# A change to a kernel

A Trainium2 kernel in raw Bass. Each change is traced through the code before it is run; then its result is given, and at the end why.

## The inputs

From the reference program:

~~~python
D_MODEL = 1024
BATCH = 1
SEQ = 4096
DEPTH = 1
DEC_BATCH = 1
DEC_SEQ = 64
PAST_LEN = 4096
CHUNK = 64
RET_HEADS = 4
RET_DK = D_MODEL // 8
RET_DV = D_MODEL // 8
RET_WIDTH = RET_HEADS * RET_DV
ATT_HEAD_DIM = 64
ATT_Q_HEADS = (D_MODEL // 2) // ATT_HEAD_DIM
ATT_KV_HEADS = 2
ATT_GROUP = ATT_Q_HEADS // ATT_KV_HEADS
ATT_WIDTH = ATT_Q_HEADS * ATT_HEAD_DIM
WINDOW = 128
MIX_WIDTH = RET_WIDTH + ATT_WIDTH
IN_WIDTH = (2 * RET_HEADS * RET_DK + RET_HEADS * RET_DV + RET_WIDTH
            + ATT_WIDTH + 2 * ATT_KV_HEADS * ATT_HEAD_DIM + ATT_WIDTH)
ROPE_BASE = 10000.0
NORM_EPS = 1e-6
GN_EPS = 1e-5
kernel_name = "hymba_retention_swa_sink_stream_step"
_drawn_inputs = setup_inputs
def setup_inputs(seed: int = 0) -> dict:
    key = jax.random.key(seed)
    ks = jax.random.split(key, 16)
    f = jnp.float32
    D = D_MODEL
    x_prompt = jax.random.normal(ks[0], (BATCH, SEQ, D), f)
    x_sample = jax.random.normal(ks[1], (DEC_BATCH, DEC_SEQ, D), f)
    c_prompt = jax.random.normal(ks[2], (BATCH, D), f)
    c_sample = jax.random.normal(ks[3], (DEC_BATCH, D), f)
    state_ret = 0.5 * jax.random.normal(ks[4], (DEPTH, DEC_BATCH, RET_HEADS, RET_DK, RET_DV), f)
    cache_k = jax.random.normal(ks[5], (DEPTH, DEC_BATCH, WINDOW, ATT_KV_HEADS, ATT_HEAD_DIM), f)
    cache_v = jax.random.normal(ks[6], (DEPTH, DEC_BATCH, WINDOW, ATT_KV_HEADS, ATT_HEAD_DIM), f)
    norm_g = 1.0 + 0.02 * jax.random.normal(ks[7], (DEPTH, D), f)
    w_ada = 0.5 * jax.random.normal(ks[8], (DEPTH, D, 3 * D), f) * D ** -0.5
    b_ada = 0.01 * jax.random.normal(ks[9], (DEPTH, 3 * D), f)
    w_in = jax.random.normal(ks[10], (DEPTH, D, IN_WIDTH), f) * D ** -0.5
    sink = 0.5 * jax.random.normal(ks[11], (DEPTH, ATT_Q_HEADS), f)
    w_out = jax.random.normal(ks[12], (DEPTH, MIX_WIDTH, D), f) * MIX_WIDTH ** -0.5
    final_g = 1.0 + 0.02 * jax.random.normal(ks[13], (D,), f)
    return {"x_prompt": x_prompt, "x_sample": x_sample, "c_prompt": c_prompt, "c_sample": c_sample,
            "state_ret": state_ret, "cache_k": cache_k, "cache_v": cache_v,
            "norm_g": norm_g, "w_ada": w_ada, "b_ada": b_ada, "w_in": w_in, "sink": sink,
            "w_out": w_out, "final_g": final_g}
def setup_inputs(seed=0):
    import zlib
    import numpy as np
    out = dict(_drawn_inputs(seed))
    spreads = {}
    factors = {'sink': 38.765, 'final_g': 7.524}
    for name, (base, spread) in spreads.items():
        noise = np.random.default_rng([zlib.crc32(name.encode()), seed]).standard_normal(out[name].shape)
        drawn = base * np.exp(spread * noise) if base else spread * noise
        out[name] = __import__('jax').numpy.asarray(drawn.astype(out[name].dtype))
    for name, factor in factors.items():
        out[name] = (out[name] * factor).astype(out[name].dtype)
    return out
~~~

## The kernel

This version passes the check below. Parts that the changes do not touch are left out, as marked.

~~~python
from contextlib import ExitStack
import concourse.bass as bass
from concourse import mybir
F32 = mybir.dt.float32
F32R = mybir.dt.float32r
ALU = mybir.AluOpType
ACT = mybir.ActivationFunctionType
P = 128
D = 1024
KC = D // P
SEQ = 4096
NT = SEQ // P
SAMPLE = NT
HALF = P // 2
COLS = 512
# ... lines 16 to 21 left out
KV = 256
# ... lines 23 to 27 left out
def build_program(nc, x_prompt, x_sample, c_prompt, c_sample, state_ret, cache_k, cache_v, norm_g, w_ada,
# ... lines 29 to 33 left out
    with ctx:
        def sb(name, shape, dt=F32, where=ctx):
            return where.enter_context(nc.sbuf_tensor(name, shape, dt))
        def sem(name):
            return ctx.enter_context(nc.semaphore(name))
        wh = sb("wh", [P, 4, KC, COLS], F32R)
        wl = sb("wl", [P, 4, KC, COLS], F32R)
        hf = sb("hf", [P, KC, P])
        hh0 = sb("hh0", [P, KC, P], F32R)
        hl0 = sb("hl0", [P, KC, P], F32R)
# ... lines 44 to 93 left out
        wkvh = sb("wkvh", [P, KC, KV], F32R)
        wkvl = sb("wkvl", [P, KC, KV], F32R)
        s_row = sb("s_row", [P, 2, 4, 2 * P])
        p_in = sb("p_in", [P, 2, 4, 2 * P])
        aqk_row = sb("aqk_row", [P, 4, 160])
# ... lines 99 to 103 left out
        v_rows = [sb(f"v_row{u}", [P, P]) for u in range(2)]
        v_prev = sb("v_prev", [P, P])
        a_gates = [sb(f"a_gate{u}", [P, COLS]) for u in range(2)]
        g_t = sb("g_t", [P, 4, 4, 32])
        yr_in = sb("yr_in", [P, COLS])
        yr_f = sb("yr_f", [P, 4, P])
        o_part = yr_f[:, :, :].rearrange("p k r -> p (k r)")
        yh = sb("yh", [P, KC, P], F32R)
        yl = sb("yl", [P, KC, P], F32R)
        out_gate = sb("out_gate", [P, D])
        fin_g = sb("fin_g", [P, D])
# ... lines 115 to 123 left out
        sink_exp = tiny_b[:, 32:40]
        row_sum = tiny_b[:, 40:48]
        den = tiny_b[:, 48:56]
        rden = tiny_b[:, 56:64]
        xts = [xt0, xt1]
        hhs, hls = [hh0, hh1], [hl0, hl1]
        stages = [stage01[:, 0], stage01[:, 1], stage23[:, 0], stage23[:, 1]]
        bank = [ctx.enter_context(nc.psum_tensor(f"bank{i}", [P, COLS], F32)) for i in range(8)]
        za0, za1, xb0, xb1, qs_b, ky_b, out_b, upd_b = bank
        swap = xb1
        x_banks = (xb0, xb1), (out_b, upd_b)
        qv_b, kg_b, out0_b, out1_b = bank[0:4]
        s_banks = bank[4:8]
        c_loaded, mod_loaded, tab_loaded, state_loaded = (sem(n) for n in ("c_loaded", "mod_loaded", "tab_loaded", "state_loaded"))
        stage_loaded = [sem(f"stage{n}_loaded") for n in range(4)]
        c_tanh, c_ready, const_set, ada_used, mod_rows_out, mod_transposed, mod_ready = (
            sem(n) for n in ("c_tanh", "c_ready", "const_set", "ada_used", "mod_rows_out",
                             "mod_transposed", "mod_ready"))
        w_hi_done, w_lo_done, gate_rows, gate_stored, b_rows_loaded = (
            sem(n) for n in ("w_hi_done", "w_lo_done", "gate_rows", "gate_stored", "b_rows_loaded"))
        x_loaded, rope_loaded, h_stored, yr_stored = (sem(n) for n in ("x_loaded", "rope_loaded", "h_stored", "yr_stored"))
        ssq_done, rstd_mean, rstd_done, xn_done, x_transposed, h_done, hi_done, lo_done = (
            sem(n) for n in ("ssq_done", "rstd_mean", "rstd_done", "xn_done", "x_transposed", "h_done", "hi_done", "lo_done"))
        za_ready = sem("za_ready")
        zq_read, q_done, qt_done, zk_read, k_done, k_transposed, kt_done = (
            sem(n) for n in ("zq_read", "q_done", "qt_done", "zk_read", "k_done", "k_transposed", "kt_done"))
        q_mul, k_mul = sem("q_mul"), sem("k_mul")
        vdec_done, v_done, rg_tanh, rg_done, s_ready, st_done, out_ready, upd_ready, state_done = (
            sem(n) for n in ("vdec_done", "v_done", "rg_tanh", "rg_done", "s_ready", "st_done", "out_ready",
                             "upd_ready", "state_done"))
# ... lines 154 to 161 stand in the diff
        b_set, b_split, bh_hi, zb_ready = (sem(n) for n in ("b_set", "b_split", "bh_hi", "zb_ready"))
        kv_done, aq_done, qk_turned, qk_hi, qk_lo, v_shifted, old_turned = (
            sem(n) for n in ("kv_done", "aq_done", "qk_turned", "qk_hi", "qk_lo", "v_shifted", "old_turned"))
        aqk_stored, aqk_loaded, g_stored, g_loaded = (
            sem(n) for n in ("aqk_stored", "aqk_loaded", "g_stored", "g_loaded"))
        p_stored = [sem(f"p{half}_stored") for half in range(2)]
        p_loaded = [sem(f"p{half}_loaded") for half in range(2)]
        sb_ready, s_masked, bias_done, sarg_done, exp_done, pt_done, pv_ready = (
            sem(n) for n in ("sb_ready", "s_masked", "bias_done", "sarg_done", "exp_done", "pt_done", "pv_ready"))
        ag_tanh, ag_done, den_done, rden_done, gate_scaled, gate_turned, ya_done, ya_hi, ya_lo = (
            sem(n) for n in ("ag_tanh", "ag_done", "den_done", "rden_done", "gate_scaled", "gate_turned", "ya_done",
                             "ya_hi", "ya_lo"))
        yr_turned = sem("yr_turned")
# ... lines 175 to 177 left out
        yr_hi, yr_split, o0_ready, o1_ready, o0_read, o1_read, x0_added, x1_added = (
            sem(n) for n in ("yr_hi", "yr_split", "o0_ready", "o1_ready", "o0_read", "o1_read", "x0_added", "x1_added"))
        fsq0_done, fsq_done, fsum_done, fmean_done, frstd_done, fin_done = (
            sem(n) for n in ("fsq0_done", "fsq_done", "fsum_done", "fmean_done", "frstd_done", "fin_done"))
        block = ctx.enter_context(nc.Block())
        def wait(eng, s, value):
            if not (isinstance(value, int) and value <= 0):
                eng.wait_ge(s, value)
        def phase_a_over(eng):
            eng.wait_ge(yr_done, SAMPLE + 1)
            eng.wait_ge(yr_stored, 16 * (SAMPLE + 1))
            eng.wait_ge(state_out, 32)
# ... lines 190 to 195 left out
        pieces = [("ada", w_ada_k[:, k, 0:2 * D]) for k in range(KC)]
# ... lines 197 to 199 left out
        N_EARLY = len(pieces)
# ... lines 201 to 226 left out
        def load_piece(eng, n):
            before = [m for m in range(n) if slot_of[m] == slot_of[n]]
            if before:
                wait_piece_used(eng, before[-1])
            if isinstance(pieces[n][1], list):
                for g, src in enumerate(pieces[n][1]):
                    eng.dma_start(stage_view(n)[g * HD:(g + 1) * HD], src).then_inc(stage_loaded[slot_of[n]], 16)
            else:
                eng.dma_start(stage_view(n), pieces[n][1]).then_inc(stage_loaded[slot_of[n]], 16)
# ... lines 236 to 254 left out
        B_KV, B_Q, B_GATE, B_OUT, B_OUT_LATE = N_EARLY, N_EARLY + 1, N_EARLY + 3, N_EARLY + 5, N_EARLY + 7
        def phase_tiles(eng, slot, last, lead=1):
# ... lines 257 to 261 left out
            for t in range(NT - 2, last + 1):
                slot(t // 2, t % 2)
        def key_rows(rows):
            return aqk_row[rows, :, P:P + 32]
        def by_blocks(ap):
# ... lines 267 to 272 stand in the diff
            return isinstance(i, int)
        def pe_turns(i, t):
            return static(i) and t in (0, SAMPLE)
        @block.sync
        def _(sp):
            for c, src in enumerate((c_prompt, c_sample)):
                sp.dma_start(c_in[:, c, :], src.rearrange("b (p k) -> (b p) k", k=KC)).then_inc(c_loaded, 16)
# ... lines 280 to 298 left out
            def load_blocks(dst, src, loaded):
                for j in range(4):
                    sp.dma_start(dst[32 * j:32 * (j + 1), :].rearrange("r (k i c) -> r k i c", i=4, c=32),
                                 src.rearrange("(i r) (k j c) -> r k i j c", r=32, j=4, c=32)[:, :, :, j, :]
                                 ).then_inc(loaded, 16)
            def slot(i, u):
# ... lines 305 to 358 left out
                if static(i) and t == 1:
                    sp.wait_ge(gate_rows, 1)
                    for j in range(2):
                        sp.dma_start(gate_dram[:, j * COLS:(j + 1) * COLS], bias_rows[32 * j:32 * j + 2, :]
                                     ).then_inc(gate_stored, 16)
                    for n in range(B_KV, B_Q + 1):
                        load_piece(sp, n)
                if static(i) and t == NT - 2:
                    load_piece(sp, B_Q + 1)
                if static(i) and t == SAMPLE:
                    sp.wait_ge(state_done, NT)
                    sp.dma_start(ret_prompt.rearrange("h k v -> k h v"), heads(state[:, :])).then_inc(state_out, 16)
                    for n in range(B_OUT, B_OUT_LATE):
                        load_piece(sp, n)
# ... lines 373 to 413 stand in the diff
                                 ).then_inc(newer_loaded, 16)
                    sp.wait_ge(v_shifted, t - 1)
                    sp.dma_start(v_rows[u][0:HALF, :], cache_v[HALF:P, :]).then_inc(newer_loaded, 16)
                if mid:
# ... lines 418 to 455 stand in the diff
                        for b in range(4):
                            sp.dma_start(old_keys[32 * b:32 * (b + 1), 2 * 32 * again:2 * 32 * (again + 1)]
                                         .rearrange("r (i c) -> r i c", i=2),
                                         cache_k[0:HALF, :].rearrange("(i r) (b c) -> r i b c", r=32, b=4)[:, :, b, :]
                                         ).then_inc(cache_loaded, 16)
                if static(i) and t == SAMPLE + 1:
                    sp.wait_ge(pv_ready, 2 * (t - 1))
                    for again in range(2):
                        sp.dma_start(v_prev[HALF * again:HALF * (again + 1), :], cache_v[0:HALF, :]).then_inc(older_v_loaded, 16)
            phase_tiles(sp, slot_b, SAMPLE + 3, lead=2)
            sp.wait_ge(kv_out, 64)
# ... lines 467 to 470 left out
        def _(pool):
# ... lines 472 to 484 left out
            def slot(i, u):
# ... lines 486 to 494 left out
                if static(i) and t == NT - 2:
                    pool.wait_ge(xn_done, NT)
                    nc.gpsimd.memset(xt0[0:HALF, :], 0.0).then_inc(b_set, 1)
# ... lines 498 to 504 stand in the diff
            def slot_b(i, u):
                t = 2 * i + u
                if not static(i) or t >= 3:
                    wait(pool, fsq_done, t - 2)
                    wait(pool, fin_done, t - 3)
# ... lines 510 to 523 left out
        def _(act):
# ... lines 525 to 533 left out
            def modulate(i, u, sample=False, chunks=range(KC)):
# ... lines 535 to 544 left out
                for k in chunks:
# ... lines 546 to 549 left out
                    src = b[:, at + lo:at + P]
                    last = nc.scalar.activation(hf[:, k, lo:P], src, ACT.Identity, bias=h_shift[:, k, c:c + 1],
                                                scale=h_scale[:, k, c:c + 1])
                last.then_inc(h_done, 1)
            def split_hb(i, u):
                t = 2 * i + u
# ... lines 556 to 563 stand in the diff
                back = not static(i) or t >= 1
                nxt = (i + (u + 1) // 2, (u + 1) % 2)
                if not static(i) or t + 1 <= SAMPLE:
                    square(*nxt)
# ... lines 568 to 584 left out
                if front:
                    if pe_turns(i, t):
                        wait(act, k_transposed, 2 if t else 1)
                        wait(act, s_ready, t)
                        nc.scalar.activation(k_t[:, :], ky_b[:, :], ACT.Copy).then_inc(kt_done, 1)
# ... lines 590 to 593 left out
            split_hi(act, FIRST_W)
            act.wait_ge(mod_ready, 1)
            modulate(0, 0, chunks=range(KC // 2))
# ... lines 597 to 603 stand in the diff
                wait(act, bias_done, n)
                wait(act, pv_ready, 2 * t)
                for j in range(4):
                    h = 4 * half + j
                    nc.scalar.activation(s_row[:, half].rearrange("p b (j s c) -> p b j s c", j=4, s=2)[:, :, j, :, :],
                                         p_in[:, half, j, :].rearrange("p (s b c) -> p b s c", s=2, b=4), ACT.Exp,
# ... lines 610 to 613 left out
            def slot_b(i, u):
                t = 2 * i + u
                front = not static(i) or t <= SAMPLE
                mid = not static(i) or 1 <= t <= SAMPLE + 1
                back = not static(i) or 2 <= t <= SAMPLE + 2
                prev = (i + (u - 1) // 2, (u + 1) % 2)
# ... lines 620 to 626 left out
                def aq_rows_out():
                    wait(act, zb_ready, 3 * t + 2)
                    for g in range(2):
                        last = nc.scalar.activation(aqk_row[:, 2 * g:2 * g + 2, 0:P].rearrange("p e (j c) -> p e j c", j=4),
                                                    by_blocks(qv_b[:, g * KV:(g + 1) * KV]), ACT.Copy)
                    last.then_inc(aq_done, 1)
                if not static(i) or t >= 3:
                    xr = xts[1 - u]
                    wait(act, x0_added, t - 2)
                    wait(act, fsum_done, t - 3)
                    nc.scalar.activation(out0_b[:, :], xr[:, 0:COLS], ACT.Square, scale=D ** -0.5, accum_out=ssq[:, 0:1]).then_inc(fsq0_done, 1)
                    wait(act, x1_added, t - 2)
                    wait(act, fsq0_done, t - 2)
# ... lines 640 to 651 stand in the diff
                    kv_rows_out()
# ... lines 653 to 667 stand in the diff
                        split_hi(act, n)
                if front:
                    wait(act, qk_turned, t + 1)
                    wait(act, sb_ready, 2 * t)
                    nc.scalar.activation(aq_h[:, :, :].rearrange("p j (i r) -> p j i r", i=4),
                                         aqk_f[:, :, 0:4, :].rearrange("p i j r -> p j i r"), ACT.Copy)
# ... lines 674 to 676 left out
                    nc.scalar.activation(ak_h[:, u, :].rearrange("p (i r) -> p i r", i=4), aqk_f[:, :, 4, :],
                                         ACT.Copy).then_inc(qk_hi, 1)
            phase_tiles(act, slot_b, SAMPLE + 3, lead=2)
        @block.vector
        def _(dve):
# ... lines 682 to 698 left out
            def split_h(i, u):
# ... lines 700 to 702 left out
                V.tensor_copy(hhs[u][:, :, :], hf[:, :, :]).then_inc(hi_done, 1)
                wait(dve, hi_done, t + 1)
                V.tensor_tensor(hls[u][:, :, :], hf[:, :, :], hhs[u][:, :, :].bitcast(F32), ALU.subtract).then_inc(lo_done, 1)
# ... lines 706 to 712 stand in the diff
                cos = rope[:, 0:64].unsqueeze(1).to_broadcast([P, 2 * RH, 64])
                V.tensor_tensor(swap[:, :].rearrange("p (h e d) -> p h e d", h=RH, e=2), z4[:, :, ::-1, :], sin,
# ... lines 715 to 719 left out
            def slot(i, u):
                t = 2 * i + u
                front = not static(i) or t <= SAMPLE
                back = not static(i) or t >= 1
                nxt = (i + (u + 1) // 2, (u + 1) % 2)
# ... lines 725 to 749 left out
                if back:
# ... lines 751 to 759 left out
                    for h in range(RH):
                        cols = slice(h * DK, (h + 1) * DK)
                        last = V.scalar_tensor_tensor(st[:, cols], st[:, cols], GAMMA[h] ** P, upd_b[:, cols], ALU.mult, ALU.add)
# ... lines 763 to 819 left out
                if static(i) and t == 1:
                    dve.wait_ge(ada_used, KC + 4)
                    dve.wait_ge(b_rows_loaded, 32)
                    for j in range(2):
                        rows = slice(32 * j, 32 * j + 2)
                        last = V.tensor_tensor(bias_rows[rows, :], xb0[rows, :], bias_rows[rows, :], ALU.add)
# ... lines 826 to 832 left out
            for j in range(4):
                dst = (h_shift if j < 2 else h_scale)[:, 4 * (j % 2):4 * (j % 2) + 4, :]
                bias = b_col[:, 4 * j:4 * j + 4].unsqueeze(2).to_broadcast([P, 4, 2])
                last = V.tensor_tensor(dst, turned[:, :, 32 * j:32 * j + 2], bias, ALU.add)
# ... lines 837 to 842 left out
            for k in range(KC // 2, KC):
                last = V.tensor_scalar(hf[:, k, :], xb1[:, (k % 4) * P:(k % 4 + 1) * P], h_scale[:, k, 0:1],
                                       h_shift[:, k, 0:1], ALU.mult, ALU.add)
            last.then_inc(h_first, 1)
            dve.wait_ge(h_first, 1)
            split_h(0, 0)
# ... lines 849 to 855 stand in the diff
                wait(dve, sb_ready, n)
                wait(dve, pt_done, n - 2)
# ... lines 858 to 860 left out
                for j in range(4):
                    h = 4 * half + j
                    src = s_banks[2 * half + j % 2][:, (j // 2) * 2 * P:(j // 2 + 1) * 2 * P]
# ... lines 864 to 872 left out
                V.tensor_tensor(sink_arg[:, hs], s_bias[:, hs], neg_sink[:, hs], ALU.subtract).then_inc(sarg_done, 1)
            def turn_p(i, u, half):
                t = 2 * i + u
                wait(dve, p_loaded[half], 16 * (t + 1))
                V.transpose(s_row[:, half].rearrange("p b n -> p (b n)"),
                            p_in[:, half].rearrange("p b n -> p (b n)")).then_inc(pt_done, 1)
            def split_yr(i, u):
                t = 2 * i + u
                wait(dve, yr_loaded, 4 * 16 * (t + 1))
                wait(dve, x1_added, t - 1)
# ... lines 883 to 892 stand in the diff
                mid = not static(i) or 1 <= t <= SAMPLE + 1
                back = not static(i) or 2 <= t <= SAMPLE + 2
                prev = (i + (u - 1) // 2, (u + 1) % 2)
# ... lines 896 to 902 stand in the diff
                    wait(dve, pv_ready, 2 * (t - 1))
                    wait(dve, gate_turned, t - 1)
                    V.tensor_tensor(ya, qv_b[:, :].rearrange("p (j i r) -> p j i r", j=4, i=4), ya, ALU.mult).then_inc(ya_done, 1)
                if mid:
                    mask_max(*prev, 0)
                    mask_max(*prev, 1)
# ... lines 909 to 922 stand in the diff
                    V.tensor_tensor(den, row_sum, sink_exp, ALU.add).then_inc(den_done, 1)
                    wait(dve, den_done, t)
                    V.reciprocal(rden, den).then_inc(rden_done, 1)
                    wait(dve, rden_done, t)
                    wait(dve, ag_done, t)
                    for b in range(4):
                        ag = heads(a_gates[1 - u][:, b * P:(b + 1) * P], 4)
# ... lines 930 to 936 stand in the diff
                        ag = heads(a_gates[u][:, b * P:(b + 1) * P], 4)
                        z = by_blocks(ag_bank(i, t)[:, (b // 2) * KV:(b // 2 + 1) * KV])[:, b % 2]
# ... lines 939 to 951 stand in the diff
                if static(i) and t == NT - 1:
                    dve.wait_ge(cache_loaded, 8 * 16)
                    V.transpose(old_keys_t, old_keys).then_inc(old_turned, 1)
                if front:
                    wait(dve, aqk_loaded, 16 * (t + 1))
                    wait(dve, qk_hi, t)
                    wait(dve, qk_lo, t)
                    V.transpose(aqk_f[:, :, :, :].rearrange("p i j r -> p (i j r)"),
                                aqk_row[:, :, :].rearrange("p b n -> p (b n)")).then_inc(qk_turned, 1)
                    wait(dve, qk_hi, t + 1)
                    V.tensor_tensor(aq_l[:, :, :].rearrange("p j (i r) -> p j i r", i=4),
                                    aqk_f[:, :, 0:4, :].rearrange("p i j r -> p j i r"),
                                    aq_h[:, :, :].rearrange("p j (i r) -> p j i r", i=4).bitcast(F32), ALU.subtract)
                    if static(i) and t == SAMPLE:
                        dve.wait_ge(old_turned, 1)
                        V.tensor_tensor(ak_l[:, 1 - u, :], old_keys_t, ak_h[:, 1 - u, :].bitcast(F32), ALU.subtract)
# ... lines 968 to 976 stand in the diff
                    wait(dve, yr_split, t - 1)
                    V.tensor_tensor(o_part, out0_b[:, :], out_gate[:, 0:COLS], ALU.mult).then_inc(o0_read, 1)
# ... lines 979 to 984 stand in the diff
                    wait(dve, o1_read, t - 1)
                    V.tensor_tensor(xr[:, COLS:D], xr[:, COLS:D], o_part, ALU.add).then_inc(x1_added, 1)
            phase_tiles(dve, slot_b, SAMPLE + 3, lead=2)
        @block.tensor
        def _(pe):
            mm = nc.tensor.matmul
            def dense(out, xh, xl, weights, part=(0, 1, 2), chunks=range(KC), first=True, last=True):
                w_hi, w_lo = weights
                passes = [(xh, w_hi), (xh, w_lo), (xl, w_hi)]
                for n in part:
                    a, b = passes[n]
                    for k in chunks:
                        ins = mm(out, a[:, k, :], b[:, k, :], start=first and n == part[0] and k == chunks[0],
                                 stop=last and n == part[-1] and k == chunks[-1])
                return ins
            def group(g):
                return wh[:, g], wl[:, g]
# ... lines 1002 to 1020 left out
            def dense_first(out, g):
# ... lines 1022 to 1028 left out
                return dense(out, hh0, hl0, group(g), part=(1,), first=False)
            def dense_kv(i, u):
                t = 2 * i + u
                wait(pe, b_split, t + 1)
                if static(i) and t == 0:
                    pe.wait_ge(w_lo_done, split_no[B_KV] + 1)
# ... lines 1035 to 1041 stand in the diff
                back = not static(i) or t >= 1
                first = static(i) and t == 0
                h_hi, h_lo = hhs[u], hls[u]
                if front:
                    if first:
                        dense_first(za0[:, :], 0).then_inc(za_ready, 1)
                    else:
                        wait(pe, lo_done, t + 1)
                        wait(pe, v_done, t)
                        dense(za0[:, :], h_hi, h_lo, group(0)).then_inc(za_ready, 1)
# ... lines 1052 to 1100 left out
                if front:
                    wait(pe, zk_read, t + 1)
                    early, late = ((0, 2), (1,)) if first else ((0, 1), (2,))
# ... lines 1104 to 1126 left out
            def scores(i, u):
                t = 2 * i + u
                if static(i) and t == 0:
                    pe.wait_ge(b_set, 2)
                wait(pe, qk_hi, t + 1)
                wait(pe, qk_lo, t + 1)
                for half in range(2):
                    wait(pe, s_masked, 2 * (t - 1) + half + 1)
                    for jl in range(2):
                        for n, (q, k) in enumerate(((aq_h, ak_h), (aq_h, ak_l), (aq_l, ak_h))):
                            for g in range(2):
                                rows = slice(g * HD, (g + 1) * HD)
                                last = mm(s_banks[2 * half + g][:, jl * 2 * P:(jl + 1) * 2 * P], q[rows, 2 * half + jl, :],
                                          k[rows, :, :], start=n == 0, stop=n == 2, tile_position=(g * HD, 0))
                    last.then_inc(sb_ready, 1)
            def weigh(i, u):
                t = 2 * i + u
                if static(i) and t == SAMPLE:
                    pe.wait_ge(older_v_loaded, 32)
                    pe.wait_ge(newer_loaded, 32)
                else:
                    wait(pe, v_shifted, t)
                wait(pe, kv_done, t + 1)
                for half in range(2):
                    wait(pe, pt_done, 2 * t + half + 1)
                    p_t = s_row[:, half].rearrange("p i (l g s r) -> p l i g s r", l=2, g=2, s=2)
                    for s in range(2):
                        for g in range(2):
                            cols = slice(g * HD, (g + 1) * HD)
                            v = v_rows[u][:, cols] if s == u else v_prev[:, cols]
                            last = mm(qv_b[cols, half * 2 * P:(half + 1) * 2 * P], v, p_t[:, :, :, g, s, :],
                                      start=s == 0, stop=s == 1, tile_position=(0, g * HD))
                    last.then_inc(pv_ready, 1)
            def slot_b(i, u):
                t = 2 * i + u
                front = not static(i) or 1 <= t <= SAMPLE
# ... lines 1163 to 1192 stand in the diff
                    weigh(*prev)
            phase_tiles(pe, slot_b, SAMPLE + 2, lead=2)
# ... lines 1195 to 1248 left out
~~~

## The check

Each version is built for the chip and then run in the instruction-level simulator with its race detector on. The run must end, and the outputs must be finite and agree with the reference within bounds. A version can fail by a data race, a semaphore race, a deadlock, NaN or inf, wrong values, a read of memory that it has not written, or a refusal by the build. The simulator fills memory that was never written with NaN and refuses most reads of bytes that still belong to an earlier tile. The race detector takes semaphore waits and drains, with what follows from them, as order. Queue order serves between TensorE's matmuls and transposes, except in the row-tile case below; on another engine it does not order a compute instruction's write after an earlier compute instruction's read, whatever the distance. It also counts as data races, when nothing orders them, two engines on one PSUM bank and 32-partition quadrant, reads included; two matmuls from different row tiles of one tiling mode into one bank and quadrant; and two Pool instructions in which different Q7 cores both read or both write the same 16 partitions, the cores being counted from each operand's start partition. A wait on an engine's compute instruction covers its earlier compute instructions. Most reads of SBUF or PSUM bytes last written under another tensor's name are refused, padding included.

## Change 1, to the kernel above

~~~diff
--- before.py
+++ after.py
@@ -154,8 +154,8 @@
         gn_stat_done, gn_mv_done, gn_var_done, gn_rstd_done, gn_done, yr_done = (
             sem(n) for n in ("gn_stat_done", "gn_mv_done", "gn_var_done", "gn_rstd_done", "gn_done", "yr_done"))
         state_out, wide_set, h_first = sem("state_out"), sem("wide_set"), sem("h_first")
-        fixed_loaded, hb_loaded, yr_loaded, cache_loaded, newer_loaded, older_v_loaded, kv_out = (
-            sem(n) for n in ("fixed_loaded", "hb_loaded", "yr_loaded", "cache_loaded", "newer_loaded",
+        fixed_loaded, out_tab_loaded, hb_loaded, yr_loaded, cache_loaded, newer_loaded, older_v_loaded, kv_out = (
+            sem(n) for n in ("fixed_loaded", "out_tab_loaded", "hb_loaded", "yr_loaded", "cache_loaded", "newer_loaded",
                              "older_v_loaded", "kv_out"))
         xb_loaded = [sem(f"xb{u}_loaded") for u in range(2)]
         y_stored = [sem(f"y{u}_stored") for u in range(2)]
@@ -267,6 +267,10 @@
             return ap.rearrange("p (j e c) -> p e j c", j=4, e=2)
         def blocked(ap):
             return ap.rearrange("p (e j c) -> p e j c", e=2, j=4)
+        def h_of(i, t):
+            return (yh, yl) if static(i) and t == 1 else (hh0, hl0)
+        def y_of(i, t):
+            return (hh0, hl0) if static(i) and t == SAMPLE else (yh, yl)
         def ag_bank(i, t):
             return out0_b if static(i) and t == 0 else kg_b
         def static(i):
@@ -373,41 +377,53 @@
             phase_tiles(sp, slot, SAMPLE + 1)
             sp.wait_ge(state_done, NT + 1)
             sp.dma_start(ret_sample.rearrange("h k v -> k h v"), heads(state_s[:, :])).then_inc(state_out, 16)
-            for n in range(B_OUT_LATE, len(pieces)):
-                load_piece(sp, n)
+            def store_blocks(dst, src, stored):
+                for i in range(4):
+                    sp.dma_start(dst.rearrange("(b r) (i n) -> r b i n", r=32, i=4)[:, :, i, :],
+                                 src[32 * i:32 * (i + 1)]).then_inc(stored, 16)
+            def aqk_out(i, u):
+                t = 2 * i + u
+                wait(sp, kv_done, t + 1)
+                wait(sp, aq_done, t + 1)
+                if static(i) and t == SAMPLE:
+                    sp.wait_ge(newer_loaded, 32)
+                store_blocks(aqk_dram[t], aqk_row, aqk_stored)
+                if static(i) and t in (NT - 1, SAMPLE):
+                    k_new, v_new = (k_prompt, v_prompt) if t == NT - 1 else (k_sample, v_sample)
+                    sp.dma_start(k_new.rearrange("p (b c) -> p b c", b=4), key_rows(slice(0, P))).then_inc(kv_out, 16)
+                    sp.dma_start(v_new, v_rows[u][:, :]).then_inc(kv_out, 16)
+            def aqk_in(i, u):
+                t = 2 * i + u
+                wait(sp, aqk_stored, 4 * 16 * (t + 1))
+                if static(i) and t in (NT - 1, SAMPLE):
+                    sp.wait_ge(kv_out, 32 * (t - NT + 2))
+                sp.dma_start(aqk_row[:, :, :].rearrange("p b n -> p (b n)"), aqk_dram[t]).then_inc(aqk_loaded, 16)
+            def p_back(i, u, half):
+                t = 2 * i + u
+                wait(sp, p_stored[half], 4 * 16 * (t + 1))
+                sp.dma_start(p_in[:, half].rearrange("p b n -> p (b n)"), p_dram[2 * t + half]).then_inc(p_loaded[half], 16)
+            load_piece(sp, B_OUT_LATE)
+            aqk_out(0, 0)
+            load_piece(sp, B_OUT_LATE + 1)
             phase_a_over(sp)
-            sp.wait_ge(gate_stored, 32)
-            load_blocks(yr_in, yr_dram[0], yr_loaded)
             sp.dma_start(mask[:, :, :], mask_tab).then_inc(fixed_loaded, 16)
             with nc.allow_non_contiguous_dma(reason="eight sinks, in the heads' order of the pairs"):
                 for g in range(2):
                     sp.dma_start(neg_sink.rearrange("p (j g) -> p j g", g=2)[:, :, g],
                                  sink[:, 4 * g:4 * g + 4].partition_broadcast(P)).then_inc(fixed_loaded, 16)
-            sp.dma_start(out_gate[:, :], gate_dram[0:1, :].partition_broadcast(P)).then_inc(fixed_loaded, 16)
-            sp.dma_start(fin_g[:, :], final_g.partition_broadcast(P)).then_inc(fixed_loaded, 16)
-            def store_blocks(dst, src, stored):
-                for i in range(4):
-                    sp.dma_start(dst.rearrange("(b r) (i n) -> r b i n", r=32, i=4)[:, :, i, :],
-                                 src[32 * i:32 * (i + 1)]).then_inc(stored, 16)
+            aqk_in(0, 0)
+            sp.wait_ge(gate_stored, 32)
+            sp.dma_start(out_gate[:, :], gate_dram[0:1, :].partition_broadcast(P)).then_inc(out_tab_loaded, 16)
+            sp.dma_start(fin_g[:, :], final_g.partition_broadcast(P)).then_inc(out_tab_loaded, 16)
+            load_blocks(yr_in, yr_dram[0], yr_loaded)
             def slot_b(i, u):
                 t = 2 * i + u
-                front = not static(i) or t <= SAMPLE
+                front = not static(i) or 1 <= t <= SAMPLE
                 mid = not static(i) or 1 <= t <= SAMPLE + 1
+                prev = (i + (u - 1) // 2, (u + 1) % 2)
                 if not static(i) or 1 <= t < SAMPLE:
                     wait(sp, b_split, t + 1)
                     sp.dma_start(hf[:, :, :].rearrange("p k r -> p (k r)"), h_dram[t + 1]).then_inc(hb_loaded, 16)
-                if not static(i) or t >= 3:
-                    wait(sp, fin_done, t - 2)
-                    if static(i) and t - 3 == SAMPLE:
-                        sp.dma_start(y_sample, xts[1 - u][HALF:P, :]).then_inc(y_stored[1 - u], 16)
-                    else:
-                        sp.dma_start(y_prompt[bass.ts(t - 3, P), :], xts[1 - u][:, :]).then_inc(y_stored[1 - u], 16)
-                if static(i) and t == SAMPLE + 2:
-                    sp.wait_ge(o1_read, NT)
-                    sp.dma_start(out_gate[:, :], gate_dram[1:2, :].partition_broadcast(P)).then_inc(fixed_loaded, 16)
-                if not static(i) or 2 <= t <= SAMPLE + 1:
-                    wait(sp, yr_turned, t - 1)
-                    load_blocks(yr_in, yr_dram[t - 1], yr_loaded)
                 if static(i) and t == SAMPLE:
                     sp.wait_ge(qk_turned, t)
                     sp.dma_start(key_rows(slice(0, HALF)), cache_k[HALF:P, :].rearrange("p (b c) -> p b c", b=4)
@@ -418,38 +434,36 @@
                     for half in range(2):
                         wait(sp, exp_done, 2 * (t - 1) + half + 1)
                         store_blocks(p_dram[2 * (t - 1) + half], s_row[:, half], p_stored[half])
+                    p_back(*prev, 0)
+                if front:
+                    aqk_out(i, u)
                 if mid:
+                    p_back(*prev, 1)
+                    wait(sp, gate_scaled, t)
+                    store_blocks(g_dram[t - 1], a_gates[1 - u][:, :].rearrange("p (b n) -> p b n", b=4), g_stored)
+                if front:
+                    aqk_in(i, u)
+                if not static(i) or t >= 3:
+                    wait(sp, fin_done, t - 2)
+                    if static(i) and t - 3 == SAMPLE:
+                        sp.dma_start(y_sample, xts[1 - u][HALF:P, :]).then_inc(y_stored[1 - u], 16)
+                    else:
+                        sp.dma_start(y_prompt[bass.ts(t - 3, P), :], xts[1 - u][:, :]).then_inc(y_stored[1 - u], 16)
+                if static(i) and t == SAMPLE + 2:
+                    sp.wait_ge(o1_read, NT)
+                    sp.dma_start(out_gate[:, :], gate_dram[1:2, :].partition_broadcast(P)).then_inc(out_tab_loaded, 16)
+                if not static(i) or 2 <= t <= SAMPLE + 1:
+                    wait(sp, yr_turned, t - 1)
+                    load_blocks(yr_in, yr_dram[t - 1], yr_loaded)
+                if mid:
+                    wait(sp, g_stored, 4 * 16 * t)
+                    sp.dma_start(a_gates[1 - u][:, :], g_dram[t - 1]).then_inc(g_loaded, 16)
                     wait(sp, y_stored[1 - u], 16 * (i - 1 + u))
                     if static(i) and t - 1 == SAMPLE:
                         sp.wait_ge(b_set, 3)
                         sp.dma_start(xts[1 - u][HALF:P, :], x_sample).then_inc(xb_loaded[1 - u], 16)
                     else:
                         sp.dma_start(xts[1 - u][:, :], x_prompt[bass.ts(t - 1, P), :]).then_inc(xb_loaded[1 - u], 16)
-                if mid:
-                    wait(sp, p_stored[0], 4 * 16 * t)
-                    sp.dma_start(p_in[:, 0].rearrange("p b n -> p (b n)"), p_dram[2 * (t - 1)]).then_inc(p_loaded[0], 16)
-                    wait(sp, gate_scaled, t)
-                    store_blocks(g_dram[t - 1], a_gates[1 - u][:, :].rearrange("p (b n) -> p b n", b=4), g_stored)
-                if front:
-                    wait(sp, kv_done, t + 1)
-                    wait(sp, aq_done, t + 1)
-                    if static(i) and t == SAMPLE:
-                        sp.wait_ge(newer_loaded, 32)
-                    store_blocks(aqk_dram[t], aqk_row, aqk_stored)
-                    if static(i) and t in (NT - 1, SAMPLE):
-                        k_new, v_new = (k_prompt, v_prompt) if t == NT - 1 else (k_sample, v_sample)
-                        sp.dma_start(k_new.rearrange("p (b c) -> p b c", b=4), key_rows(slice(0, P))).then_inc(kv_out, 16)
-                        sp.dma_start(v_new, v_rows[u][:, :]).then_inc(kv_out, 16)
-                if mid:
-                    wait(sp, p_stored[1], 4 * 16 * t)
-                    sp.dma_start(p_in[:, 1].rearrange("p b n -> p (b n)"), p_dram[2 * (t - 1) + 1]).then_inc(p_loaded[1], 16)
-                    wait(sp, g_stored, 4 * 16 * t)
-                    sp.dma_start(a_gates[1 - u][:, :], g_dram[t - 1]).then_inc(g_loaded, 16)
-                if front:
-                    wait(sp, aqk_stored, 4 * 16 * (t + 1))
-                    if static(i) and t in (NT - 1, SAMPLE):
-                        sp.wait_ge(kv_out, 32 * (t - NT + 2))
-                    sp.dma_start(aqk_row[:, :, :].rearrange("p b n -> p (b n)"), aqk_dram[t]).then_inc(aqk_loaded, 16)
                 if static(i) and t == 3:
                     sp.wait_ge(s_masked, 2)
                     for again in range(2):
@@ -498,7 +512,7 @@
             pool.wait_ge(const_set, 2)
             prep(0, 0)
             phase_tiles(pool, slot, SAMPLE + 1)
-            phase_a_over(pool)
+            pool.wait_ge(out_ready, SAMPLE + 1)
             for ak in (ak_h, ak_l):
                 nc.gpsimd.tensor_tensor(ak[:, 1, :], zero.to_broadcast([P, P]), zero.to_broadcast([P, P]), ALU.add)
             nc.gpsimd.memset(v_prev[:, :], 0.0).then_inc(b_set, 1)
@@ -556,8 +570,11 @@
                 wait(act, hb_loaded, 16 * (t + 1))
                 if static(i) and t == 0:
                     act.wait_ge(za_ready, 4 * (SAMPLE + 1))
-                wait(act, zb_ready, 3 * t)
-                nc.scalar.activation(hh0[:, :, :], hf[:, :, :], ACT.Copy).then_inc(bh_hi, 1)
+                if static(i) and t == 1:
+                    act.wait_ge(out_ready, SAMPLE + 1)
+                else:
+                    wait(act, zb_ready, 3 * t)
+                nc.scalar.activation(h_of(i, t)[0][:, :, :], hf[:, :, :], ACT.Copy).then_inc(bh_hi, 1)
             def slot(i, u):
                 t = 2 * i + u
                 front = not static(i) or t <= SAMPLE
@@ -597,7 +614,8 @@
             for n in range(FIRST_W + 1, FIRST_W + 4):
                 split_hi(act, n)
             phase_tiles(act, slot, SAMPLE + 1)
-            phase_a_over(act)
+            act.wait_ge(out_ready, SAMPLE + 1)
+            act.wait_ge(k_done, SAMPLE + 1)
             def softmax(i, u, half):
                 t = 2 * i + u
                 n = 2 * t + half + 1
@@ -640,12 +658,13 @@
                     nc.scalar.activation(out0_b[:, :], xr[:, COLS:D], ACT.Square, scale=D ** -0.5, accum_out=ssq[:, 1:2]).then_inc(fsq_done, 1)
                 if back:
                     wait(act, ya_done, t - 1)
+                    if static(i) and t == 2:
+                        act.wait_ge(zb_ready, 3 * 2)
                     wait(act, o1_ready, t - 2)
-                    nc.scalar.activation(yh[:, 4:8, :].rearrange("p j (i r) -> p j i r", i=4),
+                    nc.scalar.activation(y_of(i, t - 2)[0][:, 4:8, :].rearrange("p j (i r) -> p j i r", i=4),
                                          g_t[:, :, :, :].rearrange("p i j r -> p j i r"), ACT.Copy).then_inc(ya_hi, 1)
                 if static(i) and t == 1:
                     kv_rows_out()
-                    aq_rows_out()
                 if mid:
                     softmax(*prev, 0)
                 if front and not (static(i) and t == 1):
@@ -653,15 +672,16 @@
                 if mid:
                     softmax(*prev, 1)
                 if front:
-                    if not (static(i) and t == 1):
-                        aq_rows_out()
+                    aq_rows_out()
+                    if static(i) and t == 0:
+                        split_hb(0, 1)
                     wait(act, zb_ready, 3 * t + 3)
                     wait(act, gate_turned, t - 1)
                     for g in range(2):
                         cols = slice(g * KV, (g + 1) * KV)
                         last = nc.scalar.activation(blocked(a_gates[u][:, cols]), by_blocks(ag_bank(i, t)[:, cols]), ACT.Tanh, scale=0.5)
                     last.then_inc(ag_tanh, 1)
-                if not static(i) or t + 1 <= SAMPLE:
+                if not static(i) or 2 <= t + 1 <= SAMPLE:
                     split_hb(i + (u + 1) // 2, (u + 1) % 2)
                 if static(i) and t == 0:
                     for n in range(B_OUT_LATE, len(pieces)):
@@ -706,7 +726,8 @@
             def split_hb(i, u):
                 t = 2 * i + u
                 wait(dve, bh_hi, t + 1)
-                V.tensor_tensor(hl0[:, :, :], hf[:, :, :], hh0[:, :, :].bitcast(F32), ALU.subtract).then_inc(b_split, 1)
+                V.tensor_tensor(h_of(i, t)[1][:, :, :], hf[:, :, :], h_of(i, t)[0][:, :, :].bitcast(F32),
+                                ALU.subtract).then_inc(b_split, 1)
             def rotate(t, z, row, zread, mul, done):
                 z4 = z[:, :].rearrange("p (h e d) -> p h e d", h=RH, e=2)
                 sin = rope[:, 64:192].rearrange("p (e d) -> p e d", e=2).unsqueeze(1).to_broadcast([P, RH, 2, 64])
@@ -849,7 +870,7 @@
             for n in range(FIRST_W, FIRST_W + 4):
                 split_lo(dve, n)
             phase_tiles(dve, slot, SAMPLE + 1)
-            phase_a_over(dve)
+            dve.wait_ge(out_ready, SAMPLE + 1)
             def mask_max(i, u, half):
                 t = 2 * i + u
                 n = 2 * t + half + 1
@@ -883,10 +904,14 @@
                 V.transpose(yr_f[:, :, :].rearrange("p k r -> p (k r)"),
                             yr_in[:, :]).then_inc(yr_turned, 1)
                 wait(dve, yr_turned, t + 1)
-                wait(dve, o1_ready, t)
-                V.tensor_copy(yh[:, 0:4, :], yr_f[:, :, :]).then_inc(yr_hi, 1)
+                y_hi, y_lo = y_of(i, t)
+                if static(i) and t in (0, SAMPLE):
+                    dve.wait_ge(zb_ready, 3 * 2 if t == 0 else 3 * (SAMPLE + 1))
+                else:
+                    wait(dve, o1_ready, t)
+                V.tensor_copy(y_hi[:, 0:4, :], yr_f[:, :, :]).then_inc(yr_hi, 1)
                 wait(dve, yr_hi, t + 1)
-                V.tensor_tensor(yl[:, 0:4, :], yr_f[:, :, :], yh[:, 0:4, :].bitcast(F32), ALU.subtract).then_inc(yr_split, 1)
+                V.tensor_tensor(y_lo[:, 0:4, :], yr_f[:, :, :], y_hi[:, 0:4, :].bitcast(F32), ALU.subtract).then_inc(yr_split, 1)
             def slot_b(i, u):
                 t = 2 * i + u
                 front = not static(i) or t <= SAMPLE
@@ -896,7 +921,7 @@
                 nxt = (i + (u + 1) // 2, (u + 1) % 2)
                 ya = g_t[:, :, :, :].rearrange("p i j r -> p j i r")
                 if static(i) and t == 1:
-                    dve.wait_ge(fixed_loaded, 80)
+                    dve.wait_ge(fixed_loaded, 48)
                     V.tensor_scalar(neg_sink, neg_sink, -1.0, None, ALU.mult).then_inc(const_set, 1)
                     dve.wait_ge(const_set, 3)
                 if back:
@@ -909,14 +934,17 @@
                 if back:
                     wait(dve, ya_hi, t - 1)
                     wait(dve, o1_ready, t - 2)
-                    V.tensor_tensor(yl[:, 4:8, :].rearrange("p j (i r) -> p j i r", i=4), ya,
-                                    yh[:, 4:8, :].rearrange("p j (i r) -> p j i r", i=4).bitcast(F32),
+                    y_hi, y_lo = y_of(i, t - 2)
+                    V.tensor_tensor(y_lo[:, 4:8, :].rearrange("p j (i r) -> p j i r", i=4), ya,
+                                    y_hi[:, 4:8, :].rearrange("p j (i r) -> p j i r", i=4).bitcast(F32),
                                     ALU.subtract).then_inc(ya_lo, 1)
                 if not static(i) or t >= 3:
                     wait(dve, frstd_done, t - 2)
                     V.scalar_tensor_tensor(xts[1 - u][:, :], xts[1 - u][:, :], rstd, fin_g[:, :], ALU.mult, ALU.mult).then_inc(fin_done, 1)
-                if back:
+                if back and not (static(i) and t - 2 == SAMPLE):
                     split_yr(i - 1, u)
+                if static(i) and t == SAMPLE + 1:
+                    split_yr(i + (u - 1) // 2, (u + 1) % 2)
                 if mid:
                     wait(dve, exp_done, 2 * t)
                     wait(dve, gate_scaled, t - 1)
@@ -930,7 +958,8 @@
                         r = rden.rearrange("p (j g) -> p g j", g=2)[:, b // 2, :].unsqueeze(2).to_broadcast([P, 4, 32])
                         last = V.scalar_tensor_tensor(ag, ag, 0.5, r, ALU.mult, ALU.mult)
                     last.then_inc(gate_scaled, 1)
-                    turn_p(*prev, 0)
+                if static(i) and t == 0:
+                    split_hb(0, 1)
                 if front:
                     wait(dve, ag_tanh, t + 1)
                     for b in range(4):
@@ -939,13 +968,11 @@
                         last = V.scalar_tensor_tensor(ag, ag, 1.0, z, ALU.add, ALU.mult)
                     last.then_inc(ag_done, 1)
                 if mid:
+                    turn_p(*prev, 0)
+                if not static(i) or 2 <= t + 1 <= SAMPLE:
+                    split_hb(*nxt)
+                if mid:
                     turn_p(*prev, 1)
-                    wait(dve, g_loaded, 16 * t)
-                    wait(dve, ya_lo, t - 1)
-                    wait(dve, ya_hi, t - 1)
-                    V.transpose(g_t[:, :, :, :].rearrange("p i j r -> p (i j r)"), a_gates[1 - u][:, :]).then_inc(gate_turned, 1)
-                if not static(i) or t + 1 <= SAMPLE:
-                    split_hb(*nxt)
                 if static(i) and t == 0:
                     for n in range(B_OUT_LATE, len(pieces)):
                         split_lo(dve, n)
@@ -968,9 +995,16 @@
                     V.tensor_tensor(ak_l[:, u, :].rearrange("p (i r) -> p i r", i=4), aqk_f[:, :, 4, :],
                                     ak_h[:, u, :].rearrange("p (i r) -> p i r", i=4).bitcast(F32),
                                     ALU.subtract).then_inc(qk_lo, 1)
+                def turn_gate():
+                    wait(dve, g_loaded, 16 * t)
+                    wait(dve, ya_lo, t - 1)
+                    wait(dve, ya_hi, t - 1)
+                    V.transpose(g_t[:, :, :, :].rearrange("p i j r -> p (i j r)"), a_gates[1 - u][:, :]).then_inc(gate_turned, 1)
+                if mid and not back:
+                    turn_gate()
                 if back:
-                    if static(i) and t == SAMPLE + 2:
-                        dve.wait_ge(fixed_loaded, 96)
+                    if static(i) and t in (2, SAMPLE + 2):
+                        dve.wait_ge(out_tab_loaded, 32 if t == 2 else 48)
                     xr = xts[u]
                     wait(dve, o0_ready, t - 1)
                     wait(dve, x1_added, t - 2)
@@ -979,6 +1013,8 @@
                     wait(dve, xb_loaded[u], 16 * i)
                     wait(dve, o0_read, t - 1)
                     V.tensor_tensor(xr[:, 0:COLS], xr[:, 0:COLS], o_part, ALU.add).then_inc(x0_added, 1)
+                    if mid:
+                        turn_gate()
                     wait(dve, o1_ready, t - 1)
                     wait(dve, x0_added, t - 1)
                     V.tensor_tensor(o_part, out1_b[:, :], out_gate[:, COLS:D], ALU.mult).then_inc(o1_read, 1)
@@ -1035,7 +1071,7 @@
                     pe.wait_ge(rg_done, SAMPLE + 1)
                 else:
                     wait(pe, ag_done, t)
-                dense(kg_b[:, 0:KV], hh0, hl0, (wkvh, wkvl)).then_inc(zb_ready, 1)
+                dense(kg_b[:, 0:KV], *h_of(i, t), (wkvh, wkvl)).then_inc(zb_ready, 1)
             def slot(i, u):
                 t = 2 * i + u
                 front = not static(i) or t <= SAMPLE
@@ -1163,30 +1199,44 @@
                 mid = not static(i) or 1 <= t <= SAMPLE + 1
                 back = not static(i) or 2 <= t <= SAMPLE + 2
                 prev = (i + (u - 1) // 2, (u + 1) % 2)
-                if mid and not (static(i) and t == 1):
+                early = static(i) and t in (1, 2)
+                if mid and not early:
                     scores(*prev)
                 if front:
                     dense_kv(i, u)
+                    if static(i) and t == 2:
+                        weigh(0, 0)
+                    if early:
+                        scores(*prev)
                     wait(pe, ya_done, t - 1)
                     wait(pe, aq_done, t)
-                    dense(qv_b[:, :], hh0, hl0, group(0)).then_inc(zb_ready, 1)
-                    if static(i) and t == 1:
-                        scores(*prev)
+                    dense(qv_b[:, :], *h_of(i, t), group(0)).then_inc(zb_ready, 1)
                     wait(pe, kv_done, t + 1)
-                    dense(kg_b[:, :], hh0, hl0, group(1)).then_inc(zb_ready, 1)
+                    dense(kg_b[:, :], *h_of(i, t), group(1)).then_inc(zb_ready, 1)
                 if back:
                     if static(i) and t == 2:
                         pe.wait_ge(w_lo_done, len(split_pieces))
                         pe.wait_ge(ag_done, 1)
+                    y_hi, y_lo = y_of(i, t - 2)
+                    last_tile = static(i) and t - 2 == SAMPLE
                     wait(pe, yr_split, t - 1)
                     wait(pe, ya_hi, t - 1)
                     wait(pe, ya_lo, t - 1)
                     wait(pe, o0_read, t - 2)
                     wait(pe, fsq_done, t - 2)
-                    dense(out0_b[:, :], yh, yl, group(2)).then_inc(o0_ready, 1)
+                    dense(out0_b[:, :], y_hi, y_lo, group(2), chunks=range(4, 8) if last_tile else range(KC),
+                          first=not last_tile).then_inc(o0_ready, 1)
                     wait(pe, o1_read, t - 2)
-                    dense(out1_b[:, :], yh, yl, group(3)).then_inc(o1_ready, 1)
-                if mid:
+                    dense(out1_b[:, :], y_hi, y_lo, group(3), chunks=range(4, 8) if last_tile else range(KC),
+                          first=not last_tile).then_inc(o1_ready, 1)
+                if static(i) and t == SAMPLE + 1:
+                    pe.wait_ge(yr_split, SAMPLE + 1)
+                    pe.wait_ge(o0_read, t - 1)
+                    pe.wait_ge(fsq_done, t - 1)
+                    dense(out0_b[:, :], *y_of(i, SAMPLE), group(2), chunks=range(4), last=False)
+                    pe.wait_ge(o1_read, t - 1)
+                    dense(out1_b[:, :], *y_of(i, SAMPLE), group(3), chunks=range(4), last=False)
+                if mid and not (static(i) and t == 1):
                     wait(pe, aq_done, t + 1 if front else t)
                     if not front:
                         wait(pe, ya_done, t - 1)
~~~

### Trace

1. Hunks in order.
- Semaphores: `out_tab_loaded` is split off `fixed_loaded`.
- Helpers: `h_of` puts tile 1's h in yh/yl; `y_of` puts the sample tile's y in hh0/hl0.
- SP: new `aqk_out`, `aqk_in`, `p_back`. Tile 0's `aqk_out` goes before `phase_a_over`. `slot_b` is reordered: p0 back, aqk out, p1 back and the gate store, aqk in, y store, yr load, g load, x load.
- Pool, ACT, DVE: `phase_a_over` becomes waits on `out_ready` (ACT also on `k_done`).
- ACT: `split_hb` writes `h_of`; tile 1 is split in slot 0; `ya_hi` goes through `y_of`.
- DVE: `split_hb`, `split_yr` and the ya low part use the helpers; `fixed_loaded` goes from 80 to 48; an extra `split_yr` runs at t = SAMPLE + 1; `turn_p` and `turn_gate` move.
- PE: `early` order for slots 1 and 2, `weigh(0, 0)` in slot 2, and out0/out1 of the sample tile cut into chunks 0 to 3 (slot 33) and 4 to 7 (slot 34).

2. Table counts. SP sends mask plus two sink DMAs on `fixed_loaded`: 3·16 = 48, matching `dve.wait_ge(fixed_loaded, 48)`. `out_tab_loaded` gets 32 from out_gate and fin_g, then 16 at slot 34, matching 32 at t = 2 and 48 at t = 34. The reload waits `o1_read` ≥ 32, which is tile 31's read. The first use of fin_g is in slot 3, after slot 2's wait. Closed.

3. Phase boundary. Does dropping `phase_a_over` let new tensors overwrite phase A bytes still being stored? The placement of many of these tensors and the phase A rows are in lines left out. `out_ready` ≥ 33 shows that PE's output matmuls are done, not that `yr_stored` or `state_out` are. The printed lines do not show which names share bytes, so this stays an unproved risk.

4. Tile 1's h in yh/yl. ACT in slot 0 waits `out_ready` 33 and writes yh; DVE writes yl and raises `b_split` to 2; PE `dense_kv(0, 1)` waits that. The next writer of chunks 0 to 3 is `split_yr` of tile 0 in slot 2: `dve.wait_ge(zb_ready, 3 * 2)`, so tile 1's three products are complete. The ACT half in slot 2 waits `zb_ready` 6 as well. Tile 2's h goes to hh0 after `zb_ready` 6. Closed.

5. PE slot 2: does `weigh(0, 0)` write qv_b while ACT still reads tile 1's queries there? Its `aq_done` wait comes only after it. `dense_kv(1, 0)` runs before it and waits `b_split` 3; that needs `bh_hi` 3, which ACT issues in slot 1 after `aq_rows_out()`. A wait on an engine's compute instruction covers its earlier compute instructions, so the read is over. Then `wait(pe, ya_done, 1)` holds tile 2's qv product until DVE has taken the weighed values. Closed.

6. Middle trip, t = 10, for SP against DVE. DVE's `split_yr` of tile 8 waits `yr_loaded` 64·9. SP loads tile 0 before the slots and tile t−1 in slot t, so tile 8 is loaded in SP slot 9. That load stands behind `gate_scaled` 9, which DVE raises in its slot 9, before slot 10. No cycle. `p_back` of half 0 needs `p_stored`, hence `exp_done`; DVE's `turn_p(*prev, 0)` comes after `gate_scaled` and `ag_done`. SP's `aqk_out` waits `kv_done` and `aq_done` of tile 10, which need PE's two products. PE's qv product waits `ya_done` 9, raised at DVE's slot top from `pv_ready` 18 and `gate_turned` 9, both from slot 9 work. Closed.

7. Last trips. Slot t = 33 is i = 16, u = 1, with front false, mid and back true. DVE runs `split_yr(i - 1, u)`, tile 31, then the new block `if static(i) and t == SAMPLE + 1: split_yr(i + (u - 1) // 2, (u + 1) % 2)`, tile 32. That call begins with `wait(dve, yr_loaded, 4 * 16 * (t + 1))`, 64·33 = 2112.

Who supplies the last 64? Loads before SP slot 33 are tile 0 and slots 2 to 32 (tiles 1 to 31), 32 loads, 2048 in all. Tile 32's load is in SP slot 33: `if not static(i) or 2 <= t <= SAMPLE + 1: wait(sp, yr_turned, t - 1); load_blocks(yr_in, yr_dram[t - 1], yr_loaded)`. It is needed in the same slot number, unlike every middle trip.

8. What stands before that load on SP in slot 33? Under `if mid:` come `p_back(*prev, 1)` and `wait(sp, gate_scaled, t)`, that is `gate_scaled` ≥ 33. SP issues its stream in order, so the yr load cannot be issued until this passes.

Who raises `gate_scaled` to 33? It rises once per mid slot, slots 1 to 33. The 33rd is DVE's `last.then_inc(gate_scaled, 1)` in slot 33, inside the `if mid:` that begins `wait(dve, exp_done, 2 * t)`. That block stands after the new `split_yr`. DVE's queue is strict FIFO, and its stream does not pass an unmet wait.

The chain closes: DVE waits `yr_loaded` 2112; SP's tile 32 load waits behind `gate_scaled` 33; DVE's 33rd increment is behind the `yr_loaded` wait. Both slots are static, so phase_tiles emits them as printed. In the old order the yr load stood before SP's `gate_scaled` wait, so that code had no such edge.

9. Could another source feed either count? `yr_loaded` appears on SP's `load_blocks` for yr_in only, and `gate_scaled` on DVE's last scale only, in the printed lines. An extra increment in left-out lines would upset the counts after it, since 64·(T+1) and t are exact in each trip. The cycle stands.

10. Remaining places at the tail. Does tile 32's transpose overwrite yr_f while the low part of tile 31 reads it? Between them stand only `yr_loaded` 2112 and `x1_added` 31. The load waits `yr_turned` 32, raised before that read. On its own yr_load wait nothing covers `yr_split` 32. This would be a write-after-read race on DVE if the transpose were reached, but it lies behind the blocked wait.

PE's split product: chunks 0 to 3 start the groups with `last=False`, chunks 4 to 7 have `first=False` and stop; ACT squares into out0_b between them only for tile 31, before PE's `fsq_done` 32. PE in slot 33 waits `o0_read` 32 and `fsq_done` 32. ACT needs `x1_added` 32 for tile 31 and squares into out0_b in slot 34. These waits close no cycle, since PE raises `o0_ready` 32 and `o1_ready` 32, which DVE's `x1_added` 32 late in slot 33 waits for, ahead of them.

11. Weighing. The cycle of steps 7 and 8 is certain on every schedule once slot 33 is reached. The race of step 10 comes after it and is not met. The phase boundary of step 3 could give an earlier race, but printed lines do not prove one. The forecast is a run that stops in slot 33 with DVE on `yr_loaded` and SP on `gate_scaled`.

Verdict before the run: it deadlocks (chance of passing: 3 in 100).

### Result

The version deadlocked.

~~~text
DeadlockException: Deadlock detected!
simulate(): machine quiescent with 6 timeline(s) still parked — deadlock:
  Core 0: SP waits for DVE, DVE waits for SP.
  The program has branches, so an instruction said to be still to come may never run.
  Core 0: SP is stuck at I-1020 (DMACopy, kernel.py:382): gate_scaled (Sem202) is 32 and must be >= 33. DVE I-3306 (TensorScalarPtr, kernel.py:959) would add 1, but comes 12 instructions after I-3289, where DVE is stuck.
  Core 0: DVE is stuck at I-3289 (EventSemaphore, just before kernel.py:904): yr_loaded (Sem163) is 2048 and must be >= 2112. SP I-1027 (DMACopy, kernel.py:305) would add 16, but comes 5 instructions after I-1020, where SP is stuck; 3 more instructions would add to it.
  Core 0: PL is stuck at I-1237 (Memset, kernel.py:531): y0_stored (Sem170) is 240 and must be >= 256. SP I-1025 (DMACopy, kernel.py:451) would add 16, but comes 4 instructions after I-1020, where SP is stuck; 1 more instruction would add to it.
  Core 0: ACT is stuck at I-1919 (EventSemaphore, just before kernel.py:655): x0_added (Sem222) is 31 and must be >= 32. DVE I-3317 (TensorTensor, kernel.py:1015) would add 1, but comes 18 instructions after I-3289, where DVE is stuck; 1 more instruction would add to it.
  Core 0: PE is stuck at I-5896 (EventSemaphore, just before kernel.py:1033): yr_split (Sem217) is 32 and must be >= 33. DVE I-3295 (TensorTensor, kernel.py:914) would add 1, but comes 4 instructions after I-3289, where DVE is stuck.
~~~

## Trying a fix

Steps 7 and 8 found it: SP at `gate_scaled` 32 of 33 holds tile 32's load; DVE at `yr_loaded` 2048 of 2112 holds that increment. The load must precede SP's gate wait in slot 33. Step 10's uncovered `yr_f` overwrite needs `yr_split` 32 first.

~~~diff
--- before.py
+++ after.py
@@ -440,4 +440,7 @@
                 if mid:
                     p_back(*prev, 1)
+                    if static(i) and t == SAMPLE + 1:
+                        sp.wait_ge(yr_turned, SAMPLE)
+                        load_blocks(yr_in, yr_dram[SAMPLE], yr_loaded)
                     wait(sp, gate_scaled, t)
                     store_blocks(g_dram[t - 1], a_gates[1 - u][:, :].rearrange("p (b n) -> p b n", b=4), g_stored)
@@ -453,5 +456,5 @@
                     sp.wait_ge(o1_read, NT)
                     sp.dma_start(out_gate[:, :], gate_dram[1:2, :].partition_broadcast(P)).then_inc(out_tab_loaded, 16)
-                if not static(i) or 2 <= t <= SAMPLE + 1:
+                if not static(i) or 2 <= t <= SAMPLE:
                     wait(sp, yr_turned, t - 1)
                     load_blocks(yr_in, yr_dram[t - 1], yr_loaded)
@@ -945,4 +948,5 @@
                     split_yr(i - 1, u)
                 if static(i) and t == SAMPLE + 1:
+                    dve.wait_ge(yr_split, SAMPLE)
                     split_yr(i + (u - 1) // 2, (u + 1) % 2)
                 if mid:
~~~

Tile 32's load now needs only `yr_turned` 32, which DVE raises before its extra split, so `yr_loaded` reaches 2112 without `gate_scaled` 33. There are still 33 loads. `yr_split` 32 orders the overwrite of `yr_f`, and the `den_done` 33 wait orders the later `o_part` write behind tile 32's low part. PE's `fsq_done` 32 is reachable from ACT's slot 34. The unprinted placements behind step 3 remain the main risk. Chance of passing: 80 in 100.

The patched version passed the check.

The pass bears out the cycle and its cure; a chip run was not made. "needs only `yr_turned` 32" is false: `p_back(*prev, 1)` stands ahead, waiting for `p_stored[1]`, which does not depend on the extra split. The new `yr_split` wait was not tested alone. In slot 33 the load of `yr_in` goes back ahead of the gate wait; slots 2 to 32 keep the changed order. By the printed waits, moving DVE's extra split behind its increment of `gate_scaled` to 33 would also do, with a wait for `yr_split` 33 before `o_part`; that was not run.

## Why change 1 failed

Two in-order streams with crossed semaphore waits cannot proceed; the rule follows from the code. Before the change, SP's load stood ahead of its gate wait, and DVE split tile 32 in slot 34, after slot 33's `wait(dve, yr_split, t - 1)`.

For the second fault, the check's rule is that DVE queue order does not order a write after an earlier read. On the cycle a chip would hang too (not run), since the Trainium skill (Debugging Trainium Hangs) names unsatisfiable waits as a cause.

The trace in hindsight. Steps 7 and 8 decided it and hold. Step 10's second fault was masked by the deadlock, so no run showed it alone; the patched version waits for `yr_split` 32 there. Step 10's words that ACT squares into `out0_b` "between them" for tile 31 do not hold: PE waits for `fsq_done` 32 before chunks 0 to 3, so that square comes before both halves of the product. Step 3 rested on left-out lines about shared bytes. The patched version keeps the changed boundary waits and passes, so that doubt closes for the checker. Step 9 also leaned on unseen lines, and the message agrees with it.

To carry over. When a consumer is moved earlier in its engine's stream, or its producing DMA later in the stream of another engine, list every wait ahead of that DMA in its stream and check that none needs, directly or through a further engine, an increment that the consumer's engine issues after its wait for the DMA.
